# A change to a kernel

A Trainium2 kernel in Tile. Each change is traced through the code before it is run; then its result is given, and at the end why.

## The inputs

From the reference program:

~~~python
D_MODEL = 1024
BATCH = 1
SEQ = 256
DEPTH = 1
HEAD_DIM = 64
N_HEADS_FOX = 8
N_HEADS_MOBA = 8
FOX_WIDTH = N_HEADS_FOX * HEAD_DIM
MOBA_WIDTH = N_HEADS_MOBA * HEAD_DIM
MIX_WIDTH = FOX_WIDTH + MOBA_WIDTH
IN_WIDTH = 3 * FOX_WIDTH + 3 * MOBA_WIDTH + N_HEADS_FOX
Q_BLOCK = 128
MOBA_BLOCK = 256
MOBA_TOPK = 3
MOBA_Q_CHUNK = 64
NUM_BUCKETS = 32
MAX_DISTANCE = 128
N_EXPERTS = 32
TOP_K = 4
D_EXPERT = D_MODEL
SWIGLU_LIMIT = 7.0
SWIGLU_ALPHA = 1.702
EXPERT_ROW_BLOCK = 128
RMS_EPS = 1e-6
D_FF = 2816
F_GROUPS = 4
F_GROUP_CH = 128
F_WIDTH = F_GROUPS * F_GROUP_CH
DA_HEADS = 4
DA_HEAD_DIM = 64
DA_V_DIM = 2 * DA_HEAD_DIM
QK_WIDTH = DA_HEADS * 2 * DA_HEAD_DIM
V_WIDTH = DA_HEADS * DA_V_DIM
GATE_WIDTH = 2 * D_MODEL
IN_WIDTH_2 = F_WIDTH + 2 * QK_WIDTH + V_WIDTH + GATE_WIDTH
REL_BUCKETS = 32
REL_MAX_DIST = 128
NORM_EPS = 1e-6
SUBLN_EPS = 1e-5
_drawn_inputs = setup_inputs
def setup_inputs(seed=0):
    out = dict(first_inputs(seed))
    for name, value in second_inputs(seed + 1).items():
        if name != "x":
            out[name + "_2"] = value
    return out
def setup_inputs(seed=0):
    import zlib
    import numpy as np
    out = dict(_drawn_inputs(seed))
    spreads = {}
    factors = {'g_post_ffn': 3.39,
     'b_router': 2.841,
     'b_gate_up': 8.0,
     'b_down': 8.0,
     'ffn1_norm_2': 6.884,
     'mix_norm_2': 4.402,
     'lambda_q2_2': 37.52,
     'lambda_k2_2': 200.0,
     'subln_g_2': 179.325,
     'ffn2_norm_2': 29.562,
     'final_norm_2': 22.516,
     'rel_bias_2': 7.101,
     'lambda_k1_2': 4.118}
    for name, (base, spread) in spreads.items():
        noise = np.random.default_rng([zlib.crc32(name.encode()), seed]).standard_normal(out[name].shape)
        drawn = base * np.exp(spread * noise) if base else spread * noise
        out[name] = jnp.asarray(drawn.astype(out[name].dtype))
    for name, factor in factors.items():
        out[name] = (out[name] * factor).astype(out[name].dtype)
    return out
~~~

## The kernel

This version passes the check below. Parts that the changes do not touch are left out, as marked.

~~~python
import numpy as np
from contextlib import ExitStack
import concourse.bass as bass
import concourse.tile as tile
from concourse import mybir
import concourse._compat as _compat
def _quiet(msg, *args, **kwargs):
    pass
_compat.warn_once_per_call_stack = _quiet
_compat.log.warn_once_per_call_stack = _quiet
try:
    bass.log.warn_once_per_call_stack = _quiet
# ... lines 13 to 16 left out
BF = mybir.dt.bfloat16
# ... lines 18 to 22 left out
PSUM = bass.MemoryType.PSUM
AX = mybir.AxisListType
T, D, KD = 256, 1024, 8
NE, SL = 32, 64
# ... lines 27 to 39 left out
def _consts():
    p = np.arange(128)
    ident = np.eye(128)
    ones = np.ones((128, 128))
# ... lines 44 to 50 left out
    c1 = np.concatenate([ident, ones, iota, sel3, sel4], axis=1).astype(np.float32)
# ... lines 52 to 57 left out
    for g, (a, b) in enumerate(((0, 5), (2, 3), (1, 5), (2, 4))):
        r = slice(8 * g, 8 * g + 8)
# ... lines 60 to 78 left out
def build(tc, A, out, dbg=None):
# ... lines 80 to 83 left out
    keep = ctx.enter_context(tc.tile_pool(name="keep", bufs=1))
    rings = []
    def open_ring(n):
        cm = tc.tile_pool(name=f"ring{len(rings)}", bufs=1, reuse_waits="tile")
        rings.append({"pool": cm.__enter__(), "cm": cm, "slots": [None] * n})
# ... lines 89 to 101 left out
    ident, ones, iota, sel3 = c1[:, 0:128], c1[:, 128:256], c1[:, 256:384], c1[:, 384:416]
    sel4 = c1[:, 416:424]
    def V(name, j=None):
        a, b = _V[name]
        return vecs[:, a:b] if j is None else vecs[:, a + j:a + j + 1]
    plan = []
    def add(key, src, cols=4096, parts=128):
        plan.append((key, src, cols, parts))
# ... lines 110 to 118 left out
    for e in range(NE):
# ... lines 120 to 141 left out
    index = {it[0]: i for i, it in enumerate(plan)}
    tiles = {}
    state = {"issued": 0, "done": {}}
    first2 = index["ffn1", "gu", 0]
    last_e = index["gu", NE - 1, 0]
    second_e = index["dn", 1, 0]
    def fill():
        while state["issued"] < len(plan):
            i = state["issued"]
            key, src, cols, parts = plan[i]
            if src is None:
# ... lines 153 to 155 left out
            free = [(state["done"].get(c, 0) if c is not None else -1, r, n)
                    for r, rg in enumerate(rings[:1 if i >= first2 else 2 if i >= last_e else 4 if i >= second_e else 5])
                    for n, c in enumerate(rg["slots"]) if c is None or c in state["done"]]
# ... lines 159 to 181 left out
    def split(pool, src, shape, tag, bufs, pattern=None):
        hi = pool.tile(shape, F32R, name=tag + "h", bufs=bufs)
        lo = pool.tile(shape, F32R, name=tag + "l", bufs=bufs)
        nc.scalar.activation(hi, src, AF.Copy)
        nc.vector.tensor_tensor(lo, src, hi.bitcast(F32), op=OP.subtract)
        return hi, lo
    class Stream:
# ... lines 189 to 191 left out
        def _make(self, n):
            while self.made < min(n, len(self.pieces)):
                key, view, last = self.pieces[self.made]
# ... lines 195 to 204 left out
                nc.scalar.activation(dh, src, AF.Copy)
                nc.vector.tensor_tensor(dl, src, dh.bitcast(F32), op=OP.subtract)
                if last:
# ... lines 208 to 214 left out
        def ahead(self, n=None):
            self._make(self.used + (self.bufs - 1 if n is None else n))
    def cols(key, kk=KD, tiles_=4):
        out_ = []
        for j in range(tiles_):
            for h in range(kk // 4):
                out_.append((key, lambda c, j=j, h=h: c.rearrange("p (k n) -> p k n", k=kk)[
# ... lines 222 to 242 left out
    LNEXP = "natural_log_exp_and_others"
    nc.scalar.preload_act_table_set(LNEXP)
# ... lines 245 to 247 left out
    ps = fs.enter_context(tc.tile_pool(name="psa", bufs=2, space=PSUM))
    fp = ExitStack()
    pw = fp.enter_context(tc.tile_pool(name="pw", bufs=1, side="right"))
# ... lines 251 to 259 left out
    wr = keep.tile([128, KD, NE], F32, name="wr")
# ... lines 261 to 304 left out
    def ada_rows(j, r, tag="sc"):
# ... lines 306 to 312 left out
        if r == 0:
            ada_row[0] = pa.tile([128, 256], F32, name="row", bufs=1)
            nc.scalar.activation(ada_row[0], p, AF.Copy)
        else:
            nc.vector.tensor_add(ada_row[0], ada_row[0], p)
    def ada_sum(n, dst, b, row=None, tag="sc", bufs=2):
        row = ada_row.pop(0) if row is None else row
# ... lines 320 to 324 left out
    def sumsq_tile(pool, pst, src, k, n=KD, eng="act"):
        sq = pool.tile([128, T], F32, name="sq", bufs=3)
        nc.scalar.activation(sq, src, AF.Square)
        nc.tensor.matmul(pst, lhsT=ones, rhs=sq, start=(k == 0), stop=(k == n - 1), skip_group_check=True)
    pss = ps.tile([128, T], F32, name="sc", bufs=2)
    for k in range(KD):
        sumsq_tile(pa, pss, xT[:, k], k)
    ada_rows(0, 0)
    def newton():
        ada_cols(0, 0, 8)
        return pa.tile([128, T], F32, name="sq", bufs=3)
    rs = rstd_of(pa, pss, D, 1e-6, newton)
# ... lines 337 to 345 left out
    ws = Stream(pw, pieces, 4)
    first = [ps.tile([128, 2, T], F32, name="vv", bufs=2) for _ in range(2)]
    first += [ps.tile([128, 2, T], F32, name="mm") for _ in range(2)]
    def first_products(n, k):
        wh, wl = ws.get()
        for j in range(4):
            s = slice(128 * j, 128 * j + 128)
# ... lines 353 to 368 left out
    def high(k):
        ht[k] = pa.tile([128, T], F32, name="sq", bufs=3)
        nc.scalar.activation(ht[k], xr[:, k], AF.Identity, bias=mod[:, k:k + 1], scale=gm[:, k:k + 1])
        nc.scalar.activation(hh[:, k], ht[k], AF.Copy)
    def low(k):
        (nc.gpsimd if k else nc.vector).tensor_tensor(hl[:, k], ht.pop(k), hh[:, k].bitcast(F32), op=OP.subtract)
    def ahead(n):
        ws.ahead(min(n, 16 - ws.used))
    P = first_products
    seq = [(normed, 0), (normed, 1), (shift, 0), (scale, 0), (high, 0), (low, 0), (ahead, 1), (scale, 1), (high, 1),
           (low, 1), (ahead, 2)]
    seq += [(normed, k) for k in range(2, 6)] + [(ahead, 4), (P, 0, 0), (normed, 6), (normed, 7)]
    for q in range(4):
# ... lines 382 to 388 left out
        seq += [(P, 0, k + 1), (P, 1, k), (P, 1, k + 1), (ahead, 4)]
# ... lines 390 to 419 left out
    def proj_tile(st, p, bh, bl, kk=KD):
        for h in range(kk // 4):
            wh, wl = st.get()
            for i in range(4):
                k = 4 * h + i
                s = slice(128 * i, 128 * i + 128)
                mm3(p, wh[:, s], wl[:, s], bh[:, k], bl[:, k], k == 0, k == kk - 1)
            st.ahead()
    def proj_tok(st, p, bh, bl, between=None):
        for k in range(KD):
# ... lines 430 to 432 left out
            for tt in range(2):
                s = slice(128 * tt, 128 * tt + 128)
                mm3(p[tt], bh[:, k, s], bl[:, k, s], wh, wl, k == 0, k == KD - 1)
            st.ahead()
        return p
    bg = keep.tile([128, 3072], BF, name="bg")
    def expert_bias(i):
        b = chunk(("bexp",)) if i < 8 else None
        s, r = zip(*((slice(384 * j, 384 * j + 384), rest[:, 384 * (j % 4):384 * (j % 4) + 384])
                     for j in (i, i - 1, i - 3)))
        if i < 8:
            nc.scalar.activation(bg[0:96, s[0]], b[0:96, s[0]], AF.Copy)
            nc.gpsimd.tensor_tensor(r[0][0:64], b[0:64, s[0]], bg[0:64, s[0]], op=OP.subtract)
        if 1 <= i < 9:
            nc.scalar.activation(bg[0:64, s[1]], r[1][0:64], AF.Copy)
            nc.gpsimd.tensor_tensor(r[1][0:32], r[1][0:32], bg[0:32, s[1]], op=OP.subtract)
        if i >= 3:
            nc.vector.tensor_copy(bg[0:32, s[2]], r[2][0:32])
        if i == 7:
            release(("bexp",))
    def q_tile(n, j):
        p = ps.tile([128, T], F32, name="mm")
        proj_tile(ws, p, hh, hl)
        nc.scalar.activation(qT[n][:, j], p, AF.Copy, scale=0.125)
    def k_tile(n, j):
        p = ps.tile([128, T], F32, name="mm")
        proj_tile(ws, p, hh, hl)
        nc.vector.tensor_copy(kT[n][:, j], p)
    proj_out("a")
    for j in range(2):
        nc.vector.tensor_copy(kT["a"][:, 2 * j:2 * j + 2], first[2 + j])
        nc.scalar.activation(qT["a"][:, 2 * j:2 * j + 2], first[j], AF.Copy, scale=0.125)
    for j in range(4):
        nc.gpsimd.tensor_copy(wf[:, :, 8 * j:8 * j + 8], wf8)
    ws.ahead()
    pf = ps.tile([128, T], F32, name="mm")
    proj_tile(ws, pf, hh, hl)
    z = pf8.tile([32, T], F32, name="z")
    az = pa.tile([32, T], F32, name="sq", bufs=3)
# ... lines 472 to 480 left out
    def cum_of(hd):
        cum[hd] = pf8.tile([32, T], F32R, name="cumS", bufs=2)
        nc.scalar.activation(cum[hd], cum["A"], AF.Copy, scale=sel32[0:32, hd:hd + 1])
# ... lines 484 to 488 left out
    def forget_b():
# ... lines 490 to 492 left out
        hi = pa.tile([32, T], F32R, name="sq", bufs=3)
        lo = pa.tile([32, T], F32, name="sq", bufs=3)
        t = pa.tile([32, T], F32, name="sq", bufs=3)
        cum["A"] = pf8.tile([32, T], F32, name="z")
        nc.scalar.activation(hi, pc, AF.Copy)
# ... lines 498 to 510 left out
    for tt, p in enumerate(proj_tok(ws, [ps.tile([128, 512], F32, name="mm") for _ in range(2)], hh, hl, between)):
# ... lines 512 to 515 left out
    def scores(h):
# ... lines 517 to 525 left out
        for i, nk in enumerate((128, 256)):
            qs = slice(128 * i, 128 * i + 128)
# ... lines 528 to 532 left out
    def soft(h):
# ... lines 534 to 539 left out
        for i, (c0, c1_, b0) in enumerate(((0, 128, 128), (128, 384, 0))):
# ... lines 541 to 547 left out
    def trans(h):
# ... lines 549 to 553 left out
        if h % 2 or h > 7:
            nc.scalar.activation(st_[h], pt, AF.Copy)
        else:
            nc.vector.tensor_copy(st_[h], pt)
    def pv(h):
# ... lines 559 to 565 left out
        o = slice(64 * (h % 2), 64 * (h % 2) + 64)
# ... lines 567 to 574 left out
    def mixT(j, tag="sc", bufs=2):
# ... lines 576 to 579 left out
        nc.scalar.activation(mh[:, j], pt, AF.Copy)
        nc.vector.tensor_tensor(ml[:, j], pt, mh[:, j].bitcast(F32), op=OP.subtract)
    proj_out("b")
    for h in range(8):
# ... lines 584 to 600 left out
        if h < 2:
            for k in range(4 * h, 4 * h + 4):
                if k == 4 * h + 2:
                    soft(h)
                wh, wl = ws.get()
                for tt in range(2):
                    t_ = slice(128 * tt, 128 * tt + 128)
                    mm3(pvb[tt], hh[:, k, t_], hl[:, k, t_], wh, wl, k == 0, k == 7)
                ws.ahead()
# ... lines 610 to 633 left out
    def out_products(n):
        for _ in range(n):
            k, c, tt = units.pop(0)
            if tt == 0:
                piece[c] = ws.get()
            wh, wl = piece[c]
            s = slice(128 * tt, 128 * tt + 128)
            mm3(wacc[c, tt], mh[:, k, s], ml[:, k, s], wh, wl, k == 0, k == KD - 1)
            if tt == 1:
                ws.ahead()
# ... lines 644 to 646 left out
    def modulation():
# ... lines 648 to 652 left out
        gain_["w"] = pa.tile([128, KD, NE], F32, name="wrg")
# ... lines 654 to 656 left out
    def along(dst, col, tag="sc", bufs=2, cs=(0, 1)):
        for c in cs:
# ... lines 659 to 662 left out
            if dst[0] is None or c and dst[1] is None:
                dst[c] = p
            elif len(dst) == 2:
                nc.scalar.activation(dst[c], p, AF.Copy)
            else:
                for i in range(2):
                    nc.scalar.activation(dst[2 * c + i], p[:, 256 * i:256 * i + 256], AF.Copy)
# ... lines 670 to 679 left out
    for h in range(8, 17):
# ... lines 681 to 707 left out
        if h == 14:
            lgc = pa.tile([128, NE], F32, name="lgc")
            p = ps.tile([128, NE], F32, name="sc", bufs=2)
# ... lines 711 to 714 left out
        if h == 15:
            xt = pa.tile([128, 2, D], F32, name="qkb")
            nc.scalar.dma_start(xt, A["x"])
            lgk = keep.tile([128, KD, NE], F32, name="wr")
            xw = lgk[:, 4:6]
            p = logits_rows(slice(0, T), "sc", 2)
            r = pa.tile([128, T], F32, name="sq", bufs=3)
            nc.vector.tensor_copy(r, p)
        if h == 16:
            p = ps.tile([128, 2, NE], F32, name="sc", bufs=2)
# ... lines 725 to 748 left out
    def squares(tt, c, src):
        junk = pa.tile([128, 512], BF, name="row", bufs=1)
        nc.scalar.activation(junk, src, AF.Square, scale=1.0 / 32.0, accum_out=ssq[:, tt, c:c + 1])
# ... lines 752 to 763 left out
    def half(c):
        return slice(512 * c, 512 * c + 512)
# ... lines 766 to 775 left out
    def taken(tt, eng):
        for c in range(2):
            d, p = xT[:, 4 * c:4 * c + 4, 128 * tt:128 * tt + 128], flip.pop((tt, c))
            if eng[c] == "a":
                nc.scalar.activation(d, p, AF.Copy)
# ... lines 781 to 786 left out
    def gain_h2(tt):
        for i in range(4):
            s = slice(256 * i, 256 * i + 256)
            nc.gpsimd.tensor_mul(h2t[:, tt, s], xt[:, tt, s], gfb[i])
    gfb = [pa.tile([128, 256], F32, name="mix", bufs=4) for _ in range(4)]
    pl = ps.tile([128, 2, NE], F32, name="mix", bufs=1)
    posm = keep.tile([128, 2, NE], F32, name="posm")
    gate = keep.tile([128, 2, NE], F32, name="gate")
    cnt = keep.tile([1, NE + 1], I32, name="cnt")
# ... lines 796 to 799 left out
    lrow = pa.tile([128, T], F32, name="sq", bufs=3)
    def logits_of(tt):
        t = slice(128 * tt, 128 * tt + 128)
# ... lines 803 to 845 left out
    rows = [pa.tile([128, 256], F32, name="sq", bufs=3) for _ in range(2)]
    for i in range(2):
        nc.scalar.activation(rows[i], pa_[:, 256 * i:256 * i + 256], AF.Copy)
# ... lines 849 to 851 left out
    lr = pa.tile([128, 2, NE], F32, name="lr")
# ... lines 853 to 860 left out
    pp = ps.tile([128, 2, NE], F32, name="mm", bufs=2)
    nc.tensor.matmul(pp[:, 0], lhsT=strict, rhs=mk[:, 0], start=True, stop=True, skip_group_check=True)
    nc.tensor.matmul(pp[:, 1], lhsT=ones, rhs=mk[:, 0], start=True, stop=False, skip_group_check=True)
    nc.tensor.matmul(pp[:, 1], lhsT=strict, rhs=mk[:, 1], start=False, stop=True, skip_group_check=True)
    pcnt = ps.tile([1, NE], F32, name="mm", bufs=2)
    for tt in range(2):
        nc.tensor.matmul(pcnt, lhsT=ones[:, 0:1], rhs=mk[:, tt], start=(tt == 0), stop=(tt == 1))
# ... lines 868 to 876 left out
    nc.vector.tensor_copy(cnt[:, 0:NE], pcnt)
    nc.vector.tensor_reduce(cnt[:, NE:NE + 1], pcnt, axis=AX.X, op=OP.max)
# ... lines 879 to 897 left out
    xe = pe.tile([128, 4, 128], F32, name="xe", bufs=2)
    nc.scalar.activation(xe, p, AF.Copy)
    fs.close()
    ps = fm.enter_context(tc.tile_pool(name="pse", bufs=1, space=PSUM, reuse_waits="tile"))
    big = ExitStack()
    pacc = big.enter_context(tc.tile_pool(name="pacc", bufs=1, space=PSUM, side="right", reuse_waits="tile"))
    acc2 = [pacc.tile([128, 2, T], F32, name=f"acc{i}") for i in range(4)]
    acc = [acc2[k // 2][:, k % 2] for k in range(KD)]
    sel = pe.tile([128, NE], BF, name="sel")
    nc.vector.tensor_copy(sel, sel3)
    def slots(e, r, pair=None, S=None):
        z, nb = ("z", 1) if r else ("", 2)
        po = posm[:, :, e]
        if r:
            po = pe.tile([128, 2], F32, name="poz")
            nc.vector.tensor_scalar(po, posm[:, :, e], float(-(32 + SL * r)), None, op0=OP.add)
        made, S = S, pe.tile([128, 2, SL], F32, name="S" + z, bufs=nb) if S is None else S
        alone = r or e == NE - 1
        if alone or e % 2 == 0:
            pair = pe.tile([128, 2, 128], F32, name="Sg" + z, bufs=nb)
        c = slice(0, 128) if alone else slice(SL * (e % 2), SL * (e % 2) + SL)
        for tt in range(2):
            if made is None:
                nc.vector.tensor_scalar(S[:, tt], iota[:, 0:SL], po[:, tt:tt + 1], None, op0=OP.is_equal)
            nc.vector.tensor_scalar(pair[:, tt, c], iota[:, c], po[:, tt:tt + 1], gate[:, tt, e:e + 1],
                                    op0=OP.is_equal, op1=OP.mult)
        return S, pair
    def gather(S):
        p = ps.tile([128, 512], F32, name="rot", bufs=2)
        for tt in range(2):
            for h in range(2):
                nc.tensor.matmul(p[64 * h:64 * h + 64], lhsT=S[:, tt], rhs=h2t[:, tt, 512 * h:512 * h + 512],
                                 start=(tt == 0), stop=(tt == 1), skip_group_check=True)
        x = pe.tile([128, 512], F32, name="glu", bufs=1)
        nc.scalar.activation(x, p, AF.Copy)
        return x
    def gatherT(x, r=0):
        return actT(x, pl8.tile([128, 4, 128], F32, name="xez") if r else pe.tile([128, 4, 128], F32, name="xe", bufs=2))
    def sgT(Sg, r=0, n=128):
        p = ps.tile([128, T], F32, name="rot", bufs=2)
        for tt in range(2):
            nc.tensor.transpose(p[0:n, 128 * tt:128 * tt + 128], Sg[:, tt, 0:n], ident)
        s = pe.tile([128, T], F32, name="SgT" + ("z" if r else ""), bufs=1)
        nc.scalar.activation(s[0:n], p[0:n], AF.Copy)
        return s
    def again(src):
        w = pl8.tile([128, D], F32, name="wz", bufs=1)
        nc.sync.dma_start(w, src)
        return w
    def gate_up(e, xe, r=0, hook=None):
        pg = ps.tile([128, 512], F32, name="h", bufs=2)
        pl_ = ps.tile([128, 512], F32, name="h", bufs=2)
        lse = sel[0:96, e:e + 1].to_broadcast([96, SL])
        for j in range(4):
            w = None if r else chunk(("gu", e, j)).rearrange("p (k f) -> p k f", k=2)
            for i, p in enumerate((pg, pl_)):
                if j == 0:
                    for hf in range(2):
                        c = 1024 * i + 512 * hf
                        nc.tensor.matmul(p[64 * hf:64 * hf + 64], lhsT=lse, rhs=bg[0:96, c:c + 512], start=True,
                                         stop=False, skip_group_check=True)
                for kk in range(2):
                    k = 2 * j + kk
                    if r:
                        wk = again(A["w_gate_up"][e, 128 * k:128 * k + 128, 1024 * i:1024 * i + 1024])
                    else:
                        wk = w[:, kk, 1024 * i:1024 * i + 1024]
                    x = xe[:, k % 4, 64 * (k // 4):64 * (k // 4) + 64]
                    for hf in range(2):
                        nc.tensor.matmul(p[64 * hf:64 * hf + 64], lhsT=x, rhs=wk[:, 512 * hf:512 * hf + 512],
                                         start=False, stop=(k == KD - 1), skip_group_check=True)
            if hook:
                hook(j)
        g = pe.tile([128, 512], F32, name="glu", bufs=1)
        nc.vector.tensor_scalar(g, pg, 7.0, None, op0=OP.min)
        s = pe.tile([128, 512], F32, name="sig", bufs=1)
        nc.scalar.activation(s, g, AF.Sigmoid, scale=1.702)
        nc.vector.tensor_mul(s, g, s)
        l = pe.tile([128, 512], F32, name="yz" if r else "lin", bufs=1)
        for c in (slice(0, 256), slice(256, 512)):
            nc.vector.tensor_scalar(l[:, c], pl_[:, c], 7.0, -7.0, op0=OP.min, op1=OP.max)
            nc.vector.scalar_tensor_tensor(l[:, c], l[:, c], 1.0, s[:, c], op0=OP.add, op1=OP.mult)
        return l
    def actT(a, t=None):
        p = ps.tile([128, 4, 128], F32, name="rot", bufs=2)
        for j in range(4):
            nc.tensor.transpose(p[:, j], a[:, 128 * j:128 * j + 128], ident)
        if t is None:
            t = pe.tile([128, 4, 128], F32, name="aT", bufs=1)
        for j in (0, 2):
            nc.scalar.activation(t[:, j:j + 2], p[:, j:j + 2], AF.Copy)
        return t
# ... lines 990 to 999 stand in the diff
                if r:
                    wk = again(A["w_down"][e, 512 * c + 128 * j:512 * c + 128 * j + 128, :])
                else:
# ... lines 1003 to 1009 stand in the diff
            nc.scalar.activation(y, py, AF.Copy)
# ... lines 1011 to 1018 stand in the diff
        o = 64 * (e % 2)
        nc.scalar.activation(pair["y"][o:o + 64, 0:512], py[0:64], AF.Copy)
        nc.vector.tensor_copy(pair["y"][o:o + 64, 512:1024], py[64:128])
    pair = {}
    def combine2(s, n=128):
        y = pair["y"]
        for k in range(KD):
            nc.tensor.matmul(acc[k], lhsT=y[0:n, 128 * k:128 * k + 128], rhs=s[0:n], start=False, stop=False,
                             skip_group_check=True)
    def combine(y, s):
        for dd in range(4):
            for oh_ in range(2):
                nc.tensor.matmul(acc[4 * oh_ + dd], lhsT=y[64 * oh_:64 * oh_ + 64, 128 * dd:128 * dd + 128],
                                 rhs=s[64 * oh_:64 * oh_ + 64, :], start=False, stop=False, skip_group_check=True)
    def slots_q(e, n, shape, tag, g=None):
        po = pe.tile([128, 2], F32, name="poz", bufs=1)
        nc.vector.tensor_scalar(po, posm[:, :, e], -64.0, None, op0=OP.add)
        S = pe.tile(shape, F32, name=tag, bufs=1)
        for tt in range(2):
            nc.vector.tensor_scalar(S[:, tt, 0:32 * n].rearrange("p (g s) -> p g s", g=n),
                                    iota[:, None, 0:32].to_broadcast([128, n, 32]), po[:, tt:tt + 1],
                                    None if g is None else gate[:, tt, e:e + 1], op0=OP.is_equal,
                                    **({} if g is None else {"op1": OP.mult}))
        return S
    def gather_q(e, xe, p):
        S = slots_q(e, 1, [128, 2, SL], "Sz")
        for tt in range(2):
            for g in range(4):
                nc.tensor.matmul(p[32 * g:32 * g + 32, 0], lhsT=S[:, tt, 0:32], rhs=h2t[:, tt, T * g:T * g + T],
                                 start=(tt == 0), stop=(tt == 1), skip_group_check=True)
        x = pe.tile([128, T], F32, name="SgTz", bufs=1)
        nc.scalar.activation(x, p[:, 0], AF.Copy)
        for c in range(2):
            nc.tensor.transpose(p[:, 1, 128 * c:128 * c + 128], x[:, 128 * c:128 * c + 128], ident)
        nc.scalar.activation(xe, p[:, 1], AF.Copy)
    def gate_up_q(e, xe, p, ks):
        lse = sel[0:96, e:e + 1].to_broadcast([96, 32])
        for k in ks:
            w = chunk(("gu", e, max(k, 0) // 2)).rearrange("p (k f) -> p k f", k=2)
            for g in range(4):
                c = slice(512 * g, 512 * g + 512)
                if k < 0:
                    nc.tensor.matmul(p[32 * g:32 * g + 32], lhsT=lse, rhs=bg[0:96, c], start=True, stop=False,
                                     skip_group_check=True)
                else:
                    x = 128 * (k % 2) + 32 * (k // 2)
                    nc.tensor.matmul(p[32 * g:32 * g + 32], lhsT=xe[:, x:x + 32], rhs=w[:, k % 2, c], start=False,
                                     stop=(k == KD - 1), skip_group_check=True)
    def act_q(p, l):
        g = pe.tile([128, 512], F32, name="glu", bufs=1)[0:64]
        nc.vector.tensor_scalar(g, p[0:64], 7.0, None, op0=OP.min)
        s = pe.tile([128, 512], F32, name="sig", bufs=1)[0:64]
        nc.scalar.activation(s, g, AF.Sigmoid, scale=1.702)
        nc.vector.tensor_scalar(l, p[64:128], 7.0, -7.0, op0=OP.min, op1=OP.max)
        nc.vector.scalar_tensor_tensor(l, l, 1.0, g, op0=OP.add, op1=OP.mult)
        nc.vector.tensor_mul(l, l, s)
    def down_q(e, l):
        p = ps.tile([128, 4, 64], F32, name="rot", bufs=2)
        for j in range(4):
            nc.tensor.transpose(p[:, j], l[:, 128 * j:128 * j + 128], ident[0:64, 0:64])
        at = pe.tile([128, 4, 64], F32, name="aTq")
        nc.scalar.activation(at, p, AF.Copy)
        st = sgT(slots_q(e, 4, [128, 2, 128], "Sgz", 1), 1)
        p = ps.tile([128, 512], F32, name="h", bufs=2)
        lse = sel[0:96, e:e + 1].to_broadcast([96, 32])
        for o in range(2):
            nc.tensor.matmul(p[64 * o:64 * o + 32], lhsT=lse, rhs=bg[0:96, 2048 + 512 * o:2560 + 512 * o], start=True,
                             stop=False, skip_group_check=True)
        for j in range(4):
            for o in range(2):
                for c in range(2):
                    w = chunk(("dn", e, c)).rearrange("p (k f) -> p k f", k=4)
                    g = 64 * o + 32 * c
                    nc.tensor.matmul(p[g:g + 32], lhsT=at[:, j, 32 * c:32 * c + 32],
                                     rhs=w[:, j, 512 * o:512 * o + 512], start=(c == 1 and j == 0), stop=(j == 3),
                                     skip_group_check=True)
        y = pe.tile([128, 512], F32, name="yz", bufs=1)
        nc.scalar.activation(y, p, AF.Copy)
        return y, st
    bias2 = keep2.tile([128, 4, 2, T], F32, name="bias2")
    bscr = {}
    def buckets():
# ... lines 1101 to 1105 left out
        def hl(t, shape, nm):
            parts = []
            for i, (op, by) in enumerate(((OP.arith_shift_right, 12), (OP.bitwise_and, 4095))):
                ti = pl8.tile([128, 512], I32, name="aTz")[:, 0:shape[1]]
                nc.vector.tensor_scalar(ti, t, by, None, op0=op)
                if nm == "pk":
                    tf = pe.tile([128, 512], F32, name=("sig", "lin")[i], bufs=1)[:, 0:T]
# ... lines 1113 to 1115 left out
                parts.append(tf)
# ... lines 1117 to 1120 left out
        rel = pe.tile([128, 2, T], F32, name="glu", bufs=1)
# ... lines 1122 to 1127 left out
        nc.vector.scalar_tensor_tensor(n, rel, -1.0, rel, op0=OP.mult, op1=OP.max)
        nc.vector.tensor_scalar(bucket, rel, 0.0, 16.0, op0=OP.is_gt, op1=OP.mult)
        bscr["n"] = n
    def bucket_step(i):
        for th in BID_THR[3 * i:3 * i + 3]:
            nc.vector.scalar_tensor_tensor(bscr["b"], bscr["n"], float(th), bscr["b"], op0=OP.is_ge, op1=OP.add)
    def bias_step(b):
        m = pl8.tile([128, 2, T], U8, name="bm", bufs=1)
        nc.vector.tensor_scalar(m, bscr["b"], float(b), None, op0=OP.is_equal)
        for h in range(4):
            t0 = _V["rel_bias_2"][0] + 4 * b + h
            val = vecs[:, t0:t0 + 1]
            if b == 0:
                nc.vector.tensor_copy(bias2[:, h], val[:, :, None].to_broadcast([128, 2, T]))
            else:
                nc.vector.copy_predicated(bias2[:, h], m, val[:, :, None].to_broadcast([128, 2, T]))
    steps = [lambda i=i: bucket_step(i) for i in range(5)] + [lambda b=b: bias_step(b) for b in range(32)]
    def by_half(p):
        return p[0::2] + p[1::2]
    def ffn_pieces(n):
        gu_, dn_ = [], []
        for t in range(NFF):
            gu_.append([((n, "gu", t // 2), lambda c, t=t, i=i, h=h: c.rearrange("p (k n) -> p k n", k=KD)[
                :, 4 * h:4 * h + 4, 256 * i + 128 * (t % 2):256 * i + 128 * (t % 2) + 128],
                t % 2 == 1 and i == 1 and h == 1) for i in range(2) for h in range(2)])
            dn_.append([((n, "dn", t // 4), lambda c, t=t, h=h: c[:, 1024 * (t % 4) + 512 * h:
                                                                 1024 * (t % 4) + 512 * h + 512],
                         h == 1 and (t % 4 == 3 or t == NFF - 1)) for h in range(2)])
        out_ = by_half(gu_[0] + gu_[1])
        for t in range(2, NFF):
            out_ += gu_[t] + dn_[t - 2]
        a, b = dn_[NFF - 2:]
        return out_ + [a[0], b[0], a[1], b[1]]
    pieces = ffn_pieces("ffn1") + by_half(cols(("win2", 1))) + cols(("win2", 2)) + krows(("win2", 3), KD) \
        + krows(("win2", 0), KD)
    for j in (4, 5, 6, 7):
        pieces += cols(("win2", j))
    for j in range(KD):
        pieces += [cols(("wf",), 4, KD)[j], cols(("wa",), 4, KD)[j]]
    pieces += by_half(cols(("wout2", 0))) + cols(("wout2", 1)) + ffn_pieces("ffn2")
    def gates():
        for tt in range(2):
            nc.scalar.activation(gate[:, tt], lg[:, tt], AF.Exp, bias=nm2[:, tt:tt + 1])
            nc.vector.scalar_tensor_tensor(gate[:, tt], gate[:, tt], 1.0, mk[:, tt], op0=OP.mult, op1=OP.mult,
                                           accum_out=gs[:, tt:tt + 1])
        nc.vector.reciprocal(gs, gs)
        for tt in range(2):
            nc.vector.tensor_scalar(gate[:, tt], gate[:, tt], gs[:, tt:tt + 1], None, op0=OP.mult)
        dump("gate", gate)
    gates()
    S, Sg = slots(0, 0, None, S0)
    for i in range(4):
        nc.vector.memset(acc2[i], 0.0)
    pend = None
    fw = ExitStack()
    for e in range(NE):
        if e == 2:
            close_ring()
            pl8 = fm.enter_context(tc.tile_pool(name="pl8", bufs=1, side="right", reuse_waits="tile"))
            buckets()
        if e == NE - 1:
            close_ring()
            close_ring()
            pws = fw.enter_context(tc.tile_pool(name="pws", bufs=1, reuse_waits="tile"))
            ws = Stream(pws, pieces, 8)
        nxt = slots(e + 1, 0, Sg) if e + 1 < NE else None
        v = nc.values_load(cnt[0:1, e:e + 1], engines=[ET.PE, ET.Activation, ET.DVE], min_val=0, max_val=T,
                           skip_runtime_bounds_check_because="a count of at most 256 tokens")
        xq = pe.tile([128, T], F32, name="xq")
        lq = pe.tile([64, 512], F32, name="lq")
        ahead = {}
        def further(ks):
            with tc.If(v > SL):
                if ks[0] < 0:
                    gather_q(e, xq, ahead["gq"])
                gate_up_q(e, xq, ahead["pq"], ks)
                if ks[-1] == KD - 1:
                    act_q(ahead["pq"], lq)
        def hook(j):
            if j == 1 and nxt and e > 2:
# ... lines 1208 to 1213 stand in the diff
            if e > 2 and j == 2:
                further(range(-1, 6))
                for c in range(3):
                    release(("gu", e, c))
            if e < 3 and j < 3:
                further(range(-1 if j == 0 else 2 * j, 2 * j + 2))
                release(("gu", e, j))
        a = gate_up(e, xe, 0, hook)
        further(range(6, 8))
        release(("gu", e, 3))
# ... lines 1224 to 1238 stand in the diff
        last = down(e, at)
        with tc.If(v > SL):
            combine(*down_q(e, lq))
        for j in range(2):
            release(("dn", e, j))
        if nxt:
            Sg = nxt[1]
        for _ in range(2):
            if steps and e >= 2:
                steps.pop(0)()
    full = [ET.PE, ET.Activation, ET.DVE, ET.SP]
    why = "a count of at most 256 tokens"
    v = nc.values_load(cnt[0:1, NE:NE + 1], engines=full, min_val=0, max_val=T, skip_runtime_bounds_check_because=why)
    with tc.If(v > 32 + SL):
        for e in range(NE):
            v = nc.values_load(cnt[0:1, e:e + 1], engines=full, min_val=0, max_val=T,
                               skip_runtime_bounds_check_because=why)
            with ExitStack() as st:
                for r in range(1, 4):
                    st.enter_context(tc.If(v > 32 + SL * r))
# ... lines 1259 to 1281 stand in the diff
    nc.scalar.activation(rs_y, v, AF.Ln)
    nc.scalar.activation(rs_y, rs_y, AF.Exp, scale=-0.5)
    dump("bias2", bias2)
    fm.close()
    fb = ExitStack()
    pb2 = fb.enter_context(tc.tile_pool(name="pb2", bufs=1, side="right", reuse_waits="tile"))
    pg = fb.enter_context(tc.tile_pool(name="pg", bufs=1, space=PSUM, reuse_waits="tile"))
    def begin(xh, xl, g, make_x, add):
        sums = None
        p = [pg.tile([128, 2, T], F32, name="gu", bufs=3) for _ in range(2)]
        pss = pg.tile([128, T], F32, name="ss", bufs=1)
        w = []
        def products(k):
            if k % 4 == 0:
                w[:] = [ws.get() for _ in range(4)]
            s = slice(128 * (k % 4), 128 * (k % 4) + 128)
            for t in range(4):
                mm3(p[t // 2][:, t % 2], w[t][0][:, s], w[t][1][:, s], xh[:, k], xl[:, k], k == 0 and t % 2 == 0,
                    k == KD - 1)
        for k in range(KD + 2):
            if k < KD:
                make_x(k)
                if not add and k in (1, 3, 4):
                    ws.ahead({1: 4, 3: 2, 4: 4}[k])
                nc.scalar.activation(xh[:, k], xT[:, k], AF.Copy, scale=V(g, k))
                if k % 2:
                    sq = pb2.tile([128, 2, T], F32, name="sq", bufs=2)
                    nc.scalar.activation(sq, xT[:, k - 1:k + 1], AF.Square)
            if k > 1:
                nc.vector.scalar_tensor_tensor(xl[:, k - 2], xT[:, k - 2], V(g, k - 2), xh[:, k - 2].bitcast(F32),
                                               op0=OP.mult, op1=OP.subtract)
            if k < KD and k % 2 and add:
                if k > 1:
                    nc.vector.tensor_add(sq, sq, sums)
                sums = sq
            if not add:
                if k > 1:
                    products(k - 2)
                if k % 2 and k > 1:
                    for i in range(2):
                        nc.tensor.matmul(pss, lhsT=ones, rhs=sums[:, i], start=(k + i == 3), stop=(k + i == KD + 2),
                                         skip_group_check=True)
                if k % 2:
                    sums = sq
                if k in (5, 7):
                    ws.ahead(4)
        if add:
            for k in range(KD):
                products(k)
                if k in (3, 5):
                    ws.ahead(4)
            for i in range(2):
                nc.tensor.matmul(pss, lhsT=ones, rhs=sums[:, i], start=(i == 0), stop=(i == 1), skip_group_check=True)
        nc.scalar.preload_act_table_set(LNEXP)
        r = rstd_of(pb2, pss, D, 1e-6)
        ws.ahead()
        return p, r
    pf_now = None
    def half_down(pd, k):
        nc.vector.scalar_tensor_tensor(xT[:, k], pd[k], 0.5, xT[:, k], op0=OP.mult, op1=OP.add)
    def ffn(n, g, make_x, add):
        nonlocal pf_now
        fx = ExitStack()
        pf_now = pf_ = fx.enter_context(tc.tile_pool(name="pf" + n, bufs=1, side="right", reuse_waits="tile"))
        xhl = rings[1]["pool"].tile([128, 4096], F32R, name="ring0")
        xh, xl = (xhl[:, i:i + 2048].rearrange("p (k t) -> p k t", k=KD) for i in (0, 2048))
        first, r = begin(xh, xl, g, make_x, add)
        big.close()
        pd = big.enter_context(tc.tile_pool(name="pd" + n, bufs=1, space=PSUM, side="right",
                                            reuse_waits="tile"))
        pd = [pd.tile([128, 2, T], F32, name=f"pd{i}") for i in range(4)]
        pd = [pd[j // 2][:, j % 2] for j in range(KD)]
        act = {}
        def gu(t):
            p = pg.tile([128, 2, T], F32, name="gu", bufs=3)
            for i in range(2):
                proj_tile(ws, p[:, i], xh, xl)
            evac(t, p)
        def evac(t, p):
            a = pf_.tile([128, 2, T], F32, name="a", bufs=2)
# ... lines 1362 to 1366 left out
        def dn(ts):
            for h in range(2):
                w = [ws.get() for _ in ts]
                if len(ts) > 1 and h == 1:
                    ws.ahead(6)
                for i in range(4):
                    j = 4 * h + i
                    c = slice(128 * i, 128 * i + 128)
                    for t, (wh, wl) in zip(ts, w):
                        mm3(pd[j], wh[:, c], wl[:, c], *act[t], t == 0 and j % 2 == 0, t == NFF - 1)
                if len(ts) == 1:
                    ws.ahead()
# ... lines 1379 to 1386 left out
    def mixer(make_x):
# ... lines 1388 to 1394 left out
        dft = keep.tile([128, 1536], F32, name="bg")
# ... lines 1396 to 1412 left out
        sig = held[1][:, :].rearrange("p (k i t) -> p k i t", k=KD, i=2)
        def pt(evac):
            p = pg.tile([128, 2, T], F32, name="gu", bufs=3)[:, 0]
            proj_tile(ws, p, xh, xl)
            evac(p)
        def ptok(dst):
            p = [pg.tile([128, 512], F32, name="gu", bufs=3) for _ in range(2)]
            for tt, p in enumerate(proj_tok(ws, p, xh, xl)):
                nc.scalar.activation(dst[:, tt], p, AF.Copy, scale=rt[:, tt:tt + 1])
# ... lines 1422 to 1424 left out
        def sc2(h, qt):
# ... lines 1426 to 1432 left out
            for m in range(2):
# ... lines 1434 to 1437 left out
                pr.append(s)
# ... lines 1439 to 1446 left out
        def pa(h):
            p = ps_.tile([128, 2, T], F32, name="at", bufs=1)
# ... lines 1449 to 1453 left out
            nc.scalar.activation(at_[h], p, AF.Copy)
        def pb(h):
# ... lines 1456 to 1460 left out
            sq = pb2.tile([128, 2, T], F32, name="sq", bufs=2)[:, 0]
            nc.scalar.activation(sq, po, AF.Square)
            o = pmx.tile([128, T], F32, name="o", bufs=2)
            nc.vector.tensor_scalar(o, po, sub, None, op0=OP.mult)
            o_[h] = (o, sq)
        def pc(h):
            o, sq = o_.pop(h)
            po = pg.tile([128, T], F32, name="ss", bufs=1)
            nc.tensor.matmul(po, lhsT=ones, rhs=sq, start=True, stop=True, skip_group_check=True)
            ro = rstd_of(pmx, po, 128, 1e-5)
            nc.vector.tensor_mul(o, o, ro)
            nc.scalar.activation(oh[:, h], o, AF.Copy)
# ... lines 1473 to 1475 left out
        def fa(g):
            c = dft
            p = ps_.tile([128, 2, T], F32, name="at", bufs=1)
# ... lines 1479 to 1484 left out
            nc.scalar.activation(at_[g], p, AF.Copy)
        def fb(g):
# ... lines 1487 to 1491 left out
            nc.scalar.activation(yh[:, g], po, AF.Copy)
# ... lines 1493 to 1495 left out
        def gate(j):
            side, nt = j // 8, j % 8
            pt(lambda p: nc.vector.tensor_mul(sig[:, nt, side], p, r))
        def sigmoid(j):
            nc.scalar.activation(sig[:, j % 8, j // 8], sig[:, j % 8, j // 8], AF.Sigmoid)
# ... lines 1501 to 1506 left out
        prt = ps_.tile([128, 2, T], F32, name="at", bufs=1)
# ... lines 1508 to 1531 left out
        def split_merged(nt):
            m = ms[nt]
            nc.scalar.activation(gh[:, nt], m[:, 0], AF.Copy)
            nc.gpsimd.tensor_tensor(gl[:, nt], m[:, 0], gh[:, nt].bitcast(F32), op=OP.subtract)
        for nt in range(KD):
            p = pg.tile([128, 2, T], F32, name="gu", bufs=3)
            proj_tile(ws, p[:, 0], yh, yl, 4)
            proj_tile(ws, p[:, 1], oh, ol, 4)
            m = pmx.tile([128, 2, T], F32, name="atT", bufs=2)
            nc.vector.tensor_tensor(m, p, sig[:, nt], op=OP.mult)
            (nc.vector if nt == KD - 1 else nc.gpsimd).tensor_add(m[:, 0], m[:, 0], m[:, 1])
            ms.append(m)
# ... lines 1544 to 1549 left out
    def post_moe(k):
# ... lines 1551 to 1553 left out
        nc.vector.scalar_tensor_tensor(t, acc[k], gtf[:, k:k + 1], rs_y, op0=OP.mult, op1=OP.mult)
# ... lines 1555 to 1558 left out
    def out_proj(k):
        if k == 0:
            pp = [pg.tile([128, 2, T], F32, name="gu", bufs=3) for _ in range(2)]
            for t in range(4):
                po[t] = pp[t // 2][:, t % 2]
                wh, wl = ws.get()
                for i in range(4):
                    s = slice(128 * i, 128 * i + 128)
                    mm3(po[t], wh[:, s], wl[:, s], gh[:, i], gl[:, i], i == 0 and t % 2 == 0, False)
                ws.ahead()
        if k < 4:
            wh, wl = ws.get()
            for i in range(4):
                s = slice(128 * i, 128 * i + 128)
                mm3(po[k], wh[:, s], wl[:, s], gh[:, 4 + i], gl[:, 4 + i], False, i == 3)
            ws.ahead()
        else:
            po[k] = pg.tile([128, 2, T], F32, name="gu", bufs=3)[:, 0]
            proj_tile(ws, po[k], gh, gl)
        nc.vector.tensor_add(xT[:, k], po[k], xT[:, k])
    pd = ffn("ffn2", "ffn2_norm_2", out_proj, True)
    nc.scalar.preload_act_table_set(LNEXP)
    sums = None
    xg = pb2.tile([128, KD, T], F32, name="big_h")
    for k in range(KD):
        half_down(pd, k)
        if k % 2:
            sq = pb2.tile([128, 2, T], F32, name="sq", bufs=2)
            nc.scalar.activation(sq, xT[:, k - 1:k + 1], AF.Square)
            if k > 1:
                nc.vector.tensor_add(sq, sq, sums)
            sums = sq
    pss = pg.tile([128, T], F32, name="ss", bufs=1)
    for i in range(2):
        nc.tensor.matmul(pss, lhsT=ones, rhs=sums[:, i], start=(i == 0), stop=(i == 1), skip_group_check=True)
    for k in range(KD):
        nc.scalar.activation(xg[:, k], xT[:, k], AF.Copy, scale=V("final_norm_2", k))
    rs = rstd_of(pb2, pss, D, 1e-6, lambda: pb2.tile([128, 2, T], F32, name="sq", bufs=2)[:, 0])
# ... lines 1597 to 1613 left out
def _layout(inp):
# ... lines 1615 to 1642 left out
    a["w_router"] = np.ascontiguousarray(f["w_router"][0].reshape(KD, 128, NE).transpose(1, 0, 2))
# ... lines 1644 to 1671 left out
~~~

## The check

Each version is built for the chip and then run in the instruction-level simulator with its race detector on. The run must end, and the outputs must be finite and agree with the reference within bounds. A version can fail by a data race, a semaphore race, a deadlock, NaN or inf, wrong values, a read of memory that it has not written, or a refusal by the build. The simulator fills memory that was never written with NaN and refuses most reads of bytes that still belong to an earlier tile. Tile gives a tile its slot at its first write; tiles of one tag take their slots in the order in which the code first writes them, while other ready work may be reordered; a deadlock over slots is found when the kernel is built.

## Change 1, to the kernel above

~~~diff
--- before.py
+++ after.py
@@ -990,10 +990,13 @@
     def down(e, at, r=0):
         py = ps.tile([128, 512], F32, name="h", bufs=2)
         lse = sel[0:96, e:e + 1].to_broadcast([96, SL])
+        def part(w, oh_):
+            if e == NE - 1 and not r:
+                return w.rearrange("p (a b f) -> p b a f", b=2, f=256)[:, oh_]
+            return w[:, 512 * oh_:512 * oh_ + 512]
         for oh_ in range(2):
-            c = 2048 + 512 * oh_
-            nc.tensor.matmul(py[64 * oh_:64 * oh_ + 64], lhsT=lse, rhs=bg[0:96, c:c + 512], start=True, stop=False,
-                             skip_group_check=True)
+            nc.tensor.matmul(py[64 * oh_:64 * oh_ + 64], lhsT=lse, rhs=part(bg[0:96, 2048:3072], oh_), start=True,
+                             stop=False, skip_group_check=True)
         for c in range(2):
             w = None if r else chunk(("dn", e, c)).rearrange("p (k f) -> p k f", k=4)
             for j in range(4):
@@ -1003,7 +1006,7 @@
                     wk = w[:, j]
                 for oh_ in range(2):
                     nc.tensor.matmul(py[64 * oh_:64 * oh_ + 64], lhsT=at[:, j, 64 * c:64 * c + 64],
-                                     rhs=wk[:, 512 * oh_:512 * oh_ + 512], start=False, stop=(c == 1 and j == 3),
+                                     rhs=part(wk, oh_), start=False, stop=(c == 1 and j == 3),
                                      skip_group_check=True)
         if r:
             y = pe.tile([128, 512], F32, name="yz", bufs=1)
@@ -1011,8 +1014,8 @@
             return y
         if e == NE - 1:
             y = pe.tile([128, D], F32, name="y", bufs=1)
-            nc.scalar.activation(y[:, 0:256], py[:, 0:256], AF.Copy)
-            nc.vector.tensor_copy(y[:, 256:512], py[:, 256:512])
+            for c in (slice(0, 256), slice(256, 512)):
+                nc.vector.tensor_copy(y[:, c], py[:, c])
             return y
         if e % 2 == 0:
             pair["y"] = pe.tile([128, D], F32, name="y", bufs=1)
@@ -1208,6 +1211,8 @@
                 ahead["x"] = gather(nxt[0])
             if j == 2 and nxt and e > 2:
                 ahead["xe"] = gatherT(ahead["x"])
+            if e == NE - 1 and j == 1:
+                combine2(pend, 64)
             if j == (2 if e > 2 else 0):
                 ahead["gq"] = ps.tile([128, 2, T], F32, name="rot", bufs=2)
                 ahead["pq"] = ps.tile([128, 512], F32, name="rot", bufs=2)
@@ -1224,15 +1229,13 @@
         if e < 3:
             ahead["x"] = gather(nxt[0])
         xe = ahead.get("xe")
-        if pend is not None:
-            combine2(pend, 64 if e == NE - 1 else 128)
+        if pend is not None and e < NE - 1:
+            combine2(pend)
             pend = None
         if e % 2:
             pend = sgT(Sg)
         elif e == NE - 2:
             pend = sgT(Sg, 0, 64)
-        if e == NE - 1:
-            nc.scalar.preload_act_table_set(LNEXP)
         at = actT(a)
         if e < 3:
             xe = gatherT(ahead["x"])
@@ -1259,23 +1262,27 @@
                     S, Sz = slots(e, r)
                     az = actT(gate_up(e, gatherT(gather(S), r), r), pl8.tile([128, 512], F32, name="aTz")[:, :].rearrange("p (a b) -> p a b", a=4))
                     combine(down(e, az, r), sgT(Sz, r))
+    nc.scalar.preload_act_table_set(LNEXP)
     pss = ps.tile([128, T], F32, name="rot", bufs=2)
     sums = []
-    for dd in range(4):
-        for h in range(2):
-            nc.tensor.matmul(acc[4 * h + dd], lhsT=last[64 * h:64 * h + 64, 128 * dd:128 * dd + 128],
-                             rhs=pend[64 * h:64 * h + 64, :], start=False, stop=True, skip_group_check=True)
-        if dd % 2:
-            for i in (dd // 2, 2 + dd // 2):
-                sq = pe.tile([128, 512], F32, name=("sig", "xe", "glu", "xe")[i], bufs=1 + i % 2)[:, :].rearrange(
-                    "p (i t) -> p i t", i=2)
-                nc.scalar.activation(sq, acc2[i], AF.Square)
-                sums.append(sq)
-    for n, sq in enumerate(sums):
+    for k in range(KD):
+        h = slice(64 * (k // 2 % 2), 64 * (k // 2 % 2) + 64)
+        c = 256 * (k // 4) + 128 * (k % 2)
+        nc.tensor.matmul(acc[k], lhsT=last[h, c:c + 128], rhs=pend[h, :], start=False, stop=True,
+                         skip_group_check=True)
+        if k % 2:
+            sq = pe.tile([128, 512], F32, name="sig" if k < 2 else "xe", bufs=1 if k < 2 else 2)[:, :].rearrange(
+                "p (i t) -> p i t", i=2)
+            nc.scalar.activation(sq, acc2[k // 2], AF.Square)
+            if 1 < k < KD - 1:
+                nc.vector.tensor_add(sq, sq, sums)
+            if k < KD - 1:
+                sums = sq
+    for n, q in enumerate((sums, sq)):
         for i in range(2):
-            nc.tensor.matmul(pss, lhsT=ones, rhs=sq[:, i], start=(n + i == 0), stop=(n + i == 4),
+            nc.tensor.matmul(pss, lhsT=ones, rhs=q[:, i], start=(n + i == 0), stop=(n + i == 2),
                              skip_group_check=True)
-    ws.ahead(3)
+    ws.ahead(2)
     rs_y = keep.tile([128, KD, T], F32, name="bias8")[:, 0]
     v = pe.tile([128, 512], F32, name="lin", bufs=1)[:, 0:T]
     nc.vector.tensor_scalar(v, pss, 1.0 / D, 1e-6, op0=OP.mult, op1=OP.add)
~~~

### Trace

1. The diff, hunk by hunk.
- `down`, first hunk: new `part(w, oh_)`. For `e == NE - 1 and not r` it gives a view `p b a f` of 1024 columns; otherwise the old 512-column slice. It is used for the bias `bg[0:96, 2048:3072]`, output `py` (tag "h", one bank).
- `down`, second hunk: `rhs=part(wk, oh_)` for the expert weights.
- `down`, third hunk: the last `y` is copied from `py` in two halves, both on VectorE.
- `hook`: `combine2(pend, 64)` at e = 31, j = 1.
- Expert loop: `combine2(pend)` only for `e < NE - 1`; the old 64-row call and the table preload are taken out.
- Tail: the preload is placed after the overflow block; final products run in order of k; the squares use tag "sig" once and "xe" three times; partial sums are added on VectorE; `pss` takes four matmuls instead of eight; `ws.ahead(3)` becomes `ws.ahead(2)`.

2. Column map of `part`. With b=2 and f=256, 1024 columns give a=2. `[:, oh_]` leaves [p, 2, 256], covering columns 512a + 256·oh_ + f. So `py[64*oh_ + s, 256a + f]` holds Y[s, 512a + 256·oh_ + f]. Bias and weights go through the same map, and `bg` columns 2048 to 3071 exist (`bg` is 3072 wide).

3. Does the tail read that map? `h = slice(64 * (k // 2 % 2), ...)`, `c = 256 * (k // 4) + 128 * (k % 2)`.
- k=0: rows 0-63, c=0: Y column 0. Right.
- k=3: rows 64-127, c=128: a=0, oh=1, f=128: column 384 = 128·3. Right.
- k=4: rows 0-63, c=256: a=1: column 512. Right.
- k=7: rows 64-127, c=384: 512+256+128 = 896 = 128·7. Right.
The highest column read is 511, and the two copies write `y[:, 0:512]`, so nothing unwritten in the 1024-wide `y` is read.

4. Does `combine` for r >= 1, which reads the old map, meet the new one? `e == NE - 1 and not r` is false for r = 1..3, so `part` returns `w[:, 512*oh_:512*oh_+512]`, and `again` returns a [128, 1024] tile. `down_q` has its own products. Closed.

5. Is the 3-D moving operand legal? It is [96 or 128 partitions, 2, 256] with inner step 1 and outer step 512 elements; partitions stay in dim 0. The output is a 2-D [64, 512] slice of one bank. The count is 512 on both sides, within the 512-column limit that the Trainium skill's PSUM page gives. The hardware pattern has room for it. Whether the builder compares dimension counts or only sizes is not shown in these lines; no printed line refuses it. It remains as a small uncertainty.

6. The moved `combine2(pend, 64)`. Who writes its operands? At e=30, `pend` (from 29) is consumed by `combine2(pend)` with n=128 and set to None; then `elif e == NE - 2: pend = sgT(Sg, 0, 64)` writes `s[0:64]`. `down(30)` makes `pair["y"]` and fills rows 0-63, all 1024 columns. At e=31 the hook reads `y[0:64]` and `s[0:64]`: all written. `hook` reads `pend` as a free variable of `build`; it is assigned before the call and not reassigned inside `hook`, so the name resolves.

7. Is the pair lost or counted twice? At e=31 the old call is skipped by `e < NE - 1`, and `if e % 2: pend = sgT(Sg)` then replaces `pend`. Expert 30 is added once. For e=29 and 30 the test `e < 31` holds, so those still combine with 128 rows. Closed.

8. Slots of "y" and "SgT" (one buffer each). The e=31 `SgT` write and the e=31 `y` write come after the hook in program order; both wait for PE's reads by `combine2`. PE, in order: gate_up j=0, j=1, `combine2`, j=2, j=3, transposes, `down`. `combine2` waits for the copies of y30 from `py`, which depend only on down(30). No cycle appears. It takes no "rot" tile, so the order ahead["gq"], ahead["pq"], `sgT`, `actT` keeps its rotation apart from nothing new.

9. Copies of `y`: two `nc.vector.tensor_copy` on one engine from one bank, after the last `down` matmul. One reader engine instead of two; closed.

10. Final products and banks. `acc[k] = acc2[k // 2][:, k % 2]`, one 2 KiB bank per pair. Row tiles: bank 0 gets rows 0 (k=0,1), bank 1 rows 64 (k=2,3), bank 2 rows 0, bank 3 rows 64. The Trainium skill's PSUM page warns that different row tiles writing one bank at the same time collide. Within this loop no bank sees two row tiles. Earlier writers: the hook's row-0 products at e=31 are separated by the wait on the copy of `last`. In an overflow case, `combine` ends with acc[3] (rows 0, bank 1), then acc[7]; k=2 (rows 64, bank 1) follows k=0 and k=1, which use row tile 0 behind acc[3]. Whether that rules out a clash there stays open.

11. Squares against matmuls. At k=1 ScalarE reads acc2[0] after both its products; PE goes on with acc2[1], another bank. The same holds at k=3, 5 and 7. The bank dependency is per tile.

12. Slots of the squares. k=1: "sig". k=3: "xe" slot A, `tensor_add(sq, sq, sums)` reads "sig". k=5: "xe" slot B, adds slot A. k=7: third "xe", which needs slot A. Can it wait for ever? Slot A's readers are its own add and the k=5 add, both earlier and independent of k=7; at k=7 `1 < k < KD - 1` is false and `sums` stays slot B. Slot A frees. Earlier "xe" tiles end with gate_up(30) and gate_up(31). Each is 2 KiB, the size of [128, 4, 128] F32, so no growth.

13. `pss`: the pairs are (slot B: banks 0+1+2) and (k=7: bank 3). n+i takes 0, 1, 1, 2: start only at the first, stop only at the last. The total covers all four banks once. The adds have all operands at partition 0, so the VectorE quadrant warning does not apply.

14. Preload. Formerly before `actT(31)`, with Sigmoid possible after it in the overflow branch; now after that block and before Ln and Exp. The Trainium skill says the back end puts loads where needed; the new place is no less safe.

15. `ws.ahead(2)`. Two pieces are made instead of three. `begin` calls `ws.ahead(4)` at k=1 before `products(0)` at k=2 takes four. The first `last` flag is on the eighth of the pieces, so no ring release moves. The bodies of `_make` and `get` are left out; the printed calls need no third piece here.

16. Names: `h`, `c`, `k`, `q` are rebound in `build`; the printed later functions bind their own (`for k in`, `def sc2(h, qt)`). Closed.

17. Weighing: values agree through steps 2, 3, 7 and 13, slots through 8 and 12, and banks through 10. The riskiest new access is the permuted `rhs=part(wk, oh_)` and its reader; `c = 256 * (k // 4) + 128 * (k % 2)` closes the values. What remains is the builder's view of a 3-D moving operand against a 2-D output, and the overflow case of step 10. The forecast is that the version passes.

Verdict before the run: it passes the check (chance of passing: 83 in 100).

### Result

The version passed the check.

## Why change 1 passed

A near version failed with a data race:

~~~text
PsumBankConflict: PSUM bank conflict (core 0): PE WRITE(acc0_2200) and the earlier PE WRITE(acc0_2200) both use PSUM bank 4, partitions 0-31, and nothing orders them: the earlier instruction is PE instruction #3715 and engine PE is only synchronized with PE instructions through #3714. PSUM collision: two Tensor Engine matmuls from different row tiles (stationary operands at SBUF partitions 0 and 64, tiling mode 64x128) write the same PSUM bank quadrant (partitions 0-127 and 0-127) without ordering. The PE array runs different row tiles of one tiling mode concurrently; on trn2 this is NRT error 1004 (PSUM_COLLISION) at 4 or more fp32 columns per matmul and silently wrong sums at 1-2 columns.
[cut]
~~~

From that version to this one:

~~~diff
--- before.py
+++ after.py
@@ -993,5 +993,5 @@
         def part(w, oh_):
             if e == NE - 1 and not r:
-                return w.rearrange("p (a b f) -> p b a f", b=2, f=128)[:, oh_]
+                return w.rearrange("p (a b f) -> p b a f", b=2, f=256)[:, oh_]
             return w[:, 512 * oh_:512 * oh_ + 512]
         for oh_ in range(2):
@@ -1015,5 +1015,5 @@
         if e == NE - 1:
             y = pe.tile([128, D], F32, name="y", bufs=1)
-            for c in (slice(0, 128), slice(128, 512)):
+            for c in (slice(0, 256), slice(256, 512)):
                 nc.vector.tensor_copy(y[:, c], py[:, c])
             return y
@@ -1267,7 +1267,8 @@
     sums = []
     for k in range(KD):
-        h = slice(64 * (k % 2), 64 * (k % 2) + 64)
-        nc.tensor.matmul(acc[k], lhsT=last[h, 128 * (k // 2):128 * (k // 2) + 128], rhs=pend[h, :], start=False,
-                         stop=True, skip_group_check=True)
+        h = slice(64 * (k // 2 % 2), 64 * (k // 2 % 2) + 64)
+        c = 256 * (k // 4) + 128 * (k % 2)
+        nc.tensor.matmul(acc[k], lhsT=last[h, c:c + 128], rhs=pend[h, :], start=False, stop=True,
+                         skip_group_check=True)
         if k % 2:
             sq = pe.tile([128, 512], F32, name="sig" if k < 2 else "xe", bufs=1 if k < 2 else 2)[:, :].rearrange(
~~~

The place most easily broken is the run of final 64-row products. `acc = [acc2[k // 2][:, k % 2] ...]` puts `acc[0]` and `acc[1]` in one 2 KiB bank. The loop now visits them back to back.

The line that keeps it right is `h = slice(64 * (k // 2 % 2), 64 * (k // 2 % 2) + 64)`. k = 0, 1 use rows 0 to 63, k = 2, 3 rows 64 to 127, k = 4, 5 rows 0 to 63 and k = 6, 7 rows 64 to 127. Within this loop each bank therefore meets one row tile.

The near version had `h = slice(64 * (k % 2), ...)`: k = 0 and k = 1 wrote `acc2[0]` from partitions 0 and 64. The message names `acc0`, those two partitions and mode 64x128, so k = 0 and 1 are the likely pair. The rule comes from the message and from the Trainium skill's PSUM page: different row tiles may not write one bank at the same time.

The new row choice needs Y's column blocks 0, 1, 4, 5 in rows 0 to 63. `f=256` in `part` puts them there, and `c = 256 * (k // 4) + 128 * (k % 2)` reads them back. The sums also hold: `1 < k < KD - 1` adds at k = 3 and 5, and k = 7 enters `pss` alone.

On a chip. No chip run of this version is shown, and a pass in the simulator leaves that open.

The trace in hindsight. Step 10 decided it: it gives one row tile to each bank within the loop, which is exactly what the near version broke; step 3 closed the matching columns.

Step 7 is false in "For e=29 and 30 the test `e < 31` holds, so those still combine with 128 rows". At e = 29 `pend` is None, because e = 28 consumed and cleared it and `elif e == NE - 2` does not hold there. Only e = 30 of the two combines. The conclusion that expert 30 is added once stands.

The pass settles step 5's doubt: the builder takes the [p, 2, 256] moving operand against a 2-D output. Step 15 rested in part on the left-out bodies of `_make` and `get`. Step 10's overflow case is not settled, since no printed result shows that branch being taken.

To carry over. When 64-row matmuls accumulating into shared banks are reordered or remapped, list for each bank the start partition of every product that writes it, and keep products in one bank that have no wait or explicit drain between them on one row tile. Then check that the column map which fills those rows matches the one that reads them.
